# A change to a kernel

A Trainium2 kernel in Tile for eight cores. Each change is traced through the code before it is run; then its result is given, and at the end why.

## The reference

~~~python
import math
import jax, jax.numpy as jnp
from jax import lax
import numpy as np
D_MODEL = 2048
BATCH = 1
SEQ = 512
DEPTH = 1
CHUNK = 64
LEFT_CHUNKS = 8
BAND = LEFT_CHUNKS + 1
MIX_WIDTH = D_MODEL
ATTN_WIDTH = MIX_WIDTH // 2
POOL_WIDTH = MIX_WIDTH - ATTN_WIDTH
HEAD_DIM = 128
N_HEADS = ATTN_WIDTH // HEAD_DIM
REL_CLIP = 128
POOL_WINDOWS = (2, 4, 8, 16)
N_POOL_GROUPS = len(POOL_WINDOWS)
POOL_GROUP = POOL_WIDTH // N_POOL_GROUPS
IN_WIDTH = 3 * ATTN_WIDTH + POOL_WIDTH
D_FF = 5632
CONV_WIDTH = 3
NORM_EPS = 1e-6
kernel_name = "hybrid_chunked_attn_multiscale_pool_convffn"
def rms_norm(x, g):
    xf = x.astype(jnp.float32)
    y = xf * lax.rsqrt(jnp.mean(xf * xf, axis=-1, keepdims=True) + NORM_EPS)
    return (y * g.astype(jnp.float32)).astype(x.dtype)
def _band_bias_index():
    q_pos = np.arange(CHUNK) + LEFT_CHUNKS * CHUNK
    k_pos = np.arange(BAND * CHUNK)
    rel = np.clip(q_pos[:, None] - k_pos[None, :], -REL_CLIP, REL_CLIP)
    return (rel + REL_CLIP).astype(np.int32)
def chunked_attention(q, k, v, rel_bias):
    B, S, H, Dh = q.shape
    N = S // CHUNK
    qc = q.reshape(B, N, CHUNK, H, Dh)
    pad = ((0, 0), (LEFT_CHUNKS * CHUNK, 0), (0, 0), (0, 0))
    kc = jnp.pad(k, pad).reshape(B, N + LEFT_CHUNKS, CHUNK, H, Dh)
    vc = jnp.pad(v, pad).reshape(B, N + LEFT_CHUNKS, CHUNK, H, Dh)
    scale = 1.0 / math.sqrt(Dh)
    scores = jnp.concatenate(
        [jnp.einsum('bnqhd,bnkhd->bnhqk', qc, kc[:, j:j + N],
                    preferred_element_type=jnp.float32) for j in range(BAND)],
        axis=-1) * scale
    bias = rel_bias.astype(jnp.float32)[:, _band_bias_index()]
    scores = scores + bias[None, None]
    key_chunk = np.repeat(np.arange(BAND), CHUNK)
    valid = (jnp.arange(N)[:, None] + key_chunk[None, :]) >= LEFT_CHUNKS
    scores = jnp.where(valid[None, :, None, None, :], scores, jnp.float32(-1e30))
    probs = jax.nn.softmax(scores, axis=-1).astype(v.dtype)
    out = 0.0
    for j in range(BAND):
        out = out + jnp.einsum('bnhqk,bnkhd->bnqhd',
                               probs[..., j * CHUNK:(j + 1) * CHUNK], vc[:, j:j + N])
    return out.reshape(B, S, H, Dh)
def multiscale_pool(u, pool_w, pool_scale):
    B, S, _ = u.shape
    uf = u.astype(jnp.float32)
    cs = jnp.cumsum(uf, axis=1)
    pos_count = jnp.arange(1, S + 1, dtype=jnp.float32)
    groups = []
    for g, w in enumerate(POOL_WINDOWS):
        sl = slice(g * POOL_GROUP, (g + 1) * POOL_GROUP)
        csg = cs[..., sl]
        shifted = jnp.pad(csg, ((0, 0), (w, 0), (0, 0)))[:, :S]
        count = jnp.minimum(pos_count, jnp.float32(w))[None, :, None]
        groups.append((csg - shifted) / count - uf[..., sl])
    pooled = jnp.stack(groups, axis=2).astype(u.dtype)
    mixed = jnp.einsum('bsgc,gcd->bsgd', pooled, pool_w).reshape(B, S, POOL_WIDTH)
    return mixed * pool_scale
def causal_dwconv(u, conv_w, conv_b):
    S = u.shape[1]
    up = jnp.pad(u, ((0, 0), (CONV_WIDTH - 1, 0), (0, 0)))
    out = conv_b
    for t in range(CONV_WIDTH):
        out = out + up[:, t:t + S] * conv_w[t]
    return out
def setup_float32(seed: int = 0) -> dict:
    key = jax.random.key(0)
    ks = jax.random.split(key, 16)
    f32 = jnp.float32
    nrm = lambda k, shape, s: jax.random.normal(k, shape, f32) * s
    gain = lambda k, n: 1.0 + 0.02 * jax.random.normal(k, (DEPTH, n), f32)
    return {
        "x": nrm(ks[0], (BATCH, SEQ, D_MODEL), 1.0),
        "pre_mix_g": gain(ks[1], D_MODEL),
        "w_in": nrm(ks[2], (DEPTH, D_MODEL, IN_WIDTH), D_MODEL ** -0.5),
        "rel_bias": nrm(ks[3], (DEPTH, N_HEADS, 2 * REL_CLIP + 1), 0.1),
        "pool_w": nrm(ks[4], (DEPTH, N_POOL_GROUPS, POOL_GROUP, POOL_GROUP), POOL_GROUP ** -0.5),
        "pool_scale": gain(ks[5], POOL_WIDTH),
        "w_o": nrm(ks[6], (DEPTH, MIX_WIDTH, D_MODEL), MIX_WIDTH ** -0.5),
        "post_mix_g": gain(ks[7], D_MODEL),
        "pre_ffn_g": gain(ks[8], D_MODEL),
        "w_up": nrm(ks[9], (DEPTH, D_MODEL, 2 * D_FF), D_MODEL ** -0.5),
        "conv_w": nrm(ks[10], (DEPTH, CONV_WIDTH, 2 * D_FF), CONV_WIDTH ** -0.5),
        "conv_b": nrm(ks[11], (DEPTH, 2 * D_FF), 0.01),
        "w_down": nrm(ks[12], (DEPTH, D_FF, D_MODEL), D_FF ** -0.5),
        "post_ffn_g": gain(ks[13], D_MODEL),
    }
def reference_float32(x, pre_mix_g, w_in, rel_bias, pool_w, pool_scale, w_o, post_mix_g,
              pre_ffn_g, w_up, conv_w, conv_b, w_down, post_ffn_g):
    B, S, _ = x.shape
    for l in range(DEPTH):
        h = rms_norm(x, pre_mix_g[l])
        z = h @ w_in[l]
        q = z[..., :ATTN_WIDTH].reshape(B, S, N_HEADS, HEAD_DIM)
        k = z[..., ATTN_WIDTH:2 * ATTN_WIDTH].reshape(B, S, N_HEADS, HEAD_DIM)
        v = z[..., 2 * ATTN_WIDTH:3 * ATTN_WIDTH].reshape(B, S, N_HEADS, HEAD_DIM)
        u = z[..., 3 * ATTN_WIDTH:]
        a = chunked_attention(q, k, v, rel_bias[l]).reshape(B, S, ATTN_WIDTH)
        p = multiscale_pool(u, pool_w[l], pool_scale[l])
        m = jnp.concatenate([a, p], axis=-1) @ w_o[l]
        x = x + rms_norm(m, post_mix_g[l])
        h = rms_norm(x, pre_ffn_g[l])
        up = causal_dwconv(h @ w_up[l], conv_w[l], conv_b[l])
        y = (jax.nn.gelu(up[..., :D_FF], approximate=True) * up[..., D_FF:]) @ w_down[l]
        x = x + rms_norm(y, post_ffn_g[l])
    return x
_drawn_inputs = setup_float32
def setup_float32(seed=0):
    import zlib
    import numpy as np
    out = dict(_drawn_inputs(seed))
    spreads = {}
    factors = {'pre_mix_g': 3.249,
     'rel_bias': 5.425,
     'pool_scale': 3.342,
     'post_mix_g': 3.428,
     'pre_ffn_g': 3.434,
     'conv_b': 6.831,
     'post_ffn_g': 4.813}
    for name, (base, spread) in spreads.items():
        noise = np.random.default_rng([zlib.crc32(name.encode()), seed]).standard_normal(out[name].shape)
        drawn = base * np.exp(spread * noise) if base else spread * noise
        out[name] = __import__('jax').numpy.asarray(drawn.astype(out[name].dtype))
    for name, factor in factors.items():
        out[name] = (out[name] * factor).astype(out[name].dtype)
    return out
def setup_inputs():
    return {k: jnp.asarray(v).astype(jnp.bfloat16) for k, v in setup_float32(0).items()}
def reference(**inputs):
    out = reference_float32(**{k: v.astype(jnp.float32) for k, v in inputs.items()})
    return jax.tree.map(lambda v: v.astype(jnp.bfloat16), out)
~~~

## The kernel

This version passes the check below.

~~~python
import concourse.bass as bass
from concourse import mybir
from concourse.masks import make_identity
AF = mybir.ActivationFunctionType
OP = mybir.AluOpType
BF = mybir.dt.bfloat16
F32 = mybir.dt.float32
I32 = mybir.dt.int32
AX = mybir.AxisListType.X
GROUPS = [list(range(8))]
NT = 4
T = 128
D = 2048
FF = 5632
FC = 704
EPS = 1e-6
def input_shard_spec():
    c8 = ("core_a", "core_b", "hbm")
    return {
        "rel_bias": (None, c8, None),
        "w_o": (None, None, c8),
        "w_down": (None, None, c8),
        "post_mix_g": (None, c8),
        "pre_ffn_g": (None, c8),
        "post_ffn_g": (None, c8),
    }
def kernel(tc, ins, outs):
    nc = tc.nc
    out = outs[0]
    x = ins["x"]
    from contextlib import ExitStack
    with ExitStack() as es:
        cst = es.enter_context(tc.sbuf_pool(name="cst", bufs=1))
        wk = es.enter_context(tc.sbuf_pool(name="wk", bufs=2))
        dram = es.enter_context(tc.tile_pool(name="dram", bufs=1, space=bass.MemoryType.DRAM))
        pp = es.enter_context(tc.psum_pool(name="pp", bufs=1))
        def ps(tag, bufs, dt=F32, n=512):
            return pp.tile([128, n], dt, name=tag, tag=tag, bufs=bufs)
        from concourse.mybir import EngineType as ET
        es.enter_context(tc.manual_schedule(engines={ET.PE, ET.Activation, ET.DVE, ET.Pool, ET.SP}))
        xs = [cst.tile([128, D], BF, name=f"x{t}", tag=f"x{t}") for t in range(NT)]
        win = cst.tile([128, 16, 4, 128], BF, name="win", tag="win")
        xo = [cst.tile([128, 256], BF, name=f"xo{t}") for t in range(NT)]
        wo = cst.tile([128, 16, 256], BF, name="wo")
        wop = cst.tile([128, 8, 256], BF, name="wop")
        pwx = cst.tile([128, 2, 8, 256], BF, name="pwx", tag="actall1")
        wupa = cst.tile([128, 16, 2, 256], BF, name="wupa")
        wupb = cst.tile([128, 16, 2, 448], BF, name="wupb")
        wuph = cst.tile([128, 16, 2, 64], BF, name="wuph")
        wdn = cst.tile([128, 44, 256], BF, name="wdn")
        ga_r = cst.tile([16, 128], BF, name="ga_r")
        gb_r = cst.tile([10, 128], BF, name="gb_r")
        cr = cst.tile([8, FC], BF, name="cr")
        g1b = cst.tile([128, 256], BF, name="g1b")
        g3b = cst.tile([128, 256], BF, name="g3b")
        bx = cst.tile([1, 512], BF, name="bx")
        hk = cst.tile([128, 256], BF, name="hk")
        bxd = dram.tile([1, 512], BF, name="bxd")
        dss = [cst.tile([128, 1], F32, name=f"dss{t}") for t in range(NT)]
        zs = [cst.tile([128, 512], BF, name=f"z{t}") for t in range(NT)]
        qTs = [cst.tile([128, T], BF, name=f"qT{t}") for t in range(NT)]
        kT = cst.tile([128, NT * T], BF, name="kT")
        xTs = [cst.tile([128, 16, T], BF, name=f"xT{t}", tag=f"xT{t}") for t in range(NT)]
        apT = [cst.tile([128, 2, T], BF, name=f"apT{t}") for t in range(NT)]
        apall = [cst.tile([128, 8, 2, T], BF, name=f"apall{t}", tag=f"x{t}") for t in range(NT)]
        st = [cst.tile([128, 3], F32, name=f"st{t}") for t in range(NT)]
        stall = [cst.tile([128, 9, 3], F32, name=f"stall{t}") for t in range(NT)]
        mgs = [cst.tile([128, 256], F32, name=f"mg{t}") for t in range(NT)]
        h2s = [cst.tile([128, 2, T + 2], BF, name=f"h2s{t}") for t in range(NT)]
        h2all = [cst.tile([128, 8, 2, T + 2], BF, name=f"h2all{t}", tag=f"xT{t}" if t < 3 else "h2all3") for t in range(NT)]
        x2 = [cst.tile([128, 256], F32, name=f"x2_{t}") for t in range(NT)]
        acts = [cst.tile([128, 5, T], BF, name=f"acts{t}") for t in range(NT)]
        acth = [cst.tile([64, T], BF, name=f"acth{t}") for t in range(NT)]
        actall = [cst.tile([128, 8, 5, T], BF, name=f"actall{t}", tag=("win", "actall1")[t % 2]) for t in range(NT)]
        acthall = [cst.tile([128, 8, T], BF, name=f"acthall{t}", tag=f"acthall{t % 2}") for t in range(NT)]
        s2 = [cst.tile([128, 1], F32, name=f"s2_{t}") for t in range(NT)]
        s2all = [cst.tile([128, 9, 1], F32, name=f"s2all{t}") for t in range(NT)]
        osl = [cst.tile([128, 256], BF, name=f"osl{t}") for t in range(NT)]
        oall = [cst.tile([128, 8, 256], BF, name=f"oall{t}", tag=f"x{t}") for t in range(NT)]
        ident = cst.tile([128, 128], BF, name="ident")
        anti = cst.tile([128, 128], BF, name="anti")
        ones = cst.tile([1, 128], BF, name="ones")
        m1 = cst.tile([1, 128], BF, name="m1")
        m2 = cst.tile([1, 128], BF, name="m2")
        mhalf = cst.tile([128, 1], F32, name="mhalf")
        band = cst.tile([128, 3, 128], BF, name="band")
        gaT = cst.tile([128, 16], F32, name="gaT")
        gbT = cst.tile([128, 10], F32, name="gbT")
        prT = cst.tile([128, 40], F32, name="prT")
        prH = cst.tile([128, 4], F32, name="prH")
        rstds = [cst.tile([128, 1], F32, name=f"rstd{t}") for t in range(NT)]
        warm = cst.tile([1, 8], F32, name="warm")
        def load_x(t):
            nc.sync.dma_start(out=xs[t][:], in_=x[0, t * T:(t + 1) * T, :])
        nc.sync.dma_start(out=ga_r[:], in_=ins["pre_mix_g"][0, :].rearrange("(k p) -> k p", p=128))
        load_x(0)
        load_x(1)
        load_x(2)
        pid = nc.sync.partition_id()
        wsrc = ins["w_in"][0, :, :].rearrange("(k p) (s c) -> p k s c", p=128, s=4)
        for k0, k1 in ((0, 4), (4, 8), (8, 12), (12, 14), (14, 16)):
            for s in range(4):
                nc.sync.dma_start(out=win[:, k0:k1, s, :],
                                  in_=wsrc[:, k0:k1, s, bass.ds(pid * 128, 128)])
        load_x(3)
        nc.sync.dma_start(out=gb_r[0:2, :], in_=ins["pre_ffn_g"][0, :].rearrange("(k p) -> k p", p=128))
        nc.sync.dma_start(out=gb_r[2:10, :], in_=ins["pool_scale"][0, :].rearrange("(k p) -> k p", p=128))
        nc.sync.dma_start(out=cr[0:6, :], in_=ins["conv_w"][0].rearrange("t (v c) -> (t v) c", v=2)[:, bass.ds(pid * FC, FC)])
        nc.sync.dma_start(out=cr[6:8, :], in_=ins["conv_b"][0].rearrange("(v c) -> v c", v=2)[:, bass.ds(pid * FC, FC)])
        late = []
        def load(out, in_):
            d = nc.sync.dma_start(out=out, in_=in_)
            if len(late) >= 3:
                tc.add_manual_dep(d.ins, late[-3].ins.name,
                                  mybir.DependencyInfo(mybir.DependencyClass.Sync, mybir.DependencyReason.DATA),
                                  reason="keep the DMA queue short")
            late.append(d)
        pwsrc = ins["pool_w"][0].rearrange("g (h p) d -> p (g h) d", p=128)
        for b in range(2):
            load(pwx[:, 0, b * 4:b * 4 + 4, :], pwsrc[:, b * 4:b * 4 + 4, :])
        wosrc = ins["w_o"][0].rearrange("(k p) c -> p k c", p=128)
        for k0 in range(8, 16, 4):
            load(wo[:, k0:k0 + 4, :], wosrc[:, k0:k0 + 4, :])
        for k0 in range(0, 8, 4):
            load(wo[:, k0:k0 + 4, :], wosrc[:, k0:k0 + 4, :])
        load(g1b[:], ins["post_mix_g"][0:1, :].broadcast_to([128, 256]))
        for t in range(NT):
            load(xo[t][:], x[0, t * T:(t + 1) * T, bass.ds(pid * 256, 256)])
        usrc = ins["w_up"][0].rearrange("(k p) (v c) -> p k v c", p=128, v=2)
        for k0 in range(0, 16, 4):
            for v in range(2):
                load(wupa[:, k0:k0 + 4, v, :], usrc[:, k0:k0 + 4, v, bass.ds(pid * FC, 256)])
        for k0 in range(0, 16, 2):
            for v in range(2):
                load(wupb[:, k0:k0 + 2, v, :], usrc[:, k0:k0 + 2, v, bass.ds(pid * FC + 256, 448)])
        load(g3b[:], ins["post_ffn_g"][0:1, :].broadcast_to([128, 256]))
        wds = ins["w_down"][0]
        wdr = wds.rearrange("(r f) c -> r f c", r=8)
        for r in range(8):
            load(wdn[:, r * 5:(r + 1) * 5, :], wdr[r, 0:640, :].rearrange("(j p) c -> p j c", p=128))
        for h in range(2):
            load(wdn[h * 64:(h + 1) * 64, 40:44, :],
                 wds.rearrange("(q h f) c -> h f q c", q=4, h=2)[h, 640:704, :, :])
        nc.gpsimd.dma_start(out=bx[0:1, 0:257], in_=ins["rel_bias"][0, :, :])
        make_identity(nc, ident[:])
        nc.vector.memset(warm[:], 0.0)
        nc.scalar.activation(out=warm[:, 0:1], in_=warm[:, 1:2], func=AF.Exp)
        nc.gpsimd.memset(anti[:], 0.0)
        nc.gpsimd.affine_select(out=anti[:], in_=anti[:], compare_op=OP.not_equal, fill=1.0, base=-127,
                                pattern=[[1, 128]], channel_multiplier=1)
        lag_i = wk.tile([128, 2, 128], I32, name="lag_i", bufs=1)
        pos_i = wk.tile([128, 128], I32, name="pos_i", bufs=1)
        nc.gpsimd.iota(lag_i[:], pattern=[[128, 2], [1, 128]], base=0, channel_multiplier=-1)
        nc.gpsimd.iota(pos_i[:], pattern=[[1, 128]], base=1, channel_multiplier=0)
        nc.gpsimd.tensor_copy(out=bx[0:1, 257:512], in_=bx[0:1, 256:257].broadcast_to([1, 255]))
        nc.gpsimd.dma_start(out=bxd[:], in_=bx[:])
        bxa = bxd[:]
        nc.gpsimd.dma_start(out=hk[:], in_=bass.AP(bxa.tensor, bxa.offset + 1, [[1, 128], [1, 256]]))
        nc.vector.memset(mhalf[:], -0.5)
        nc.vector.memset(ones[:], 1.0)
        nc.vector.memset(m1[:], 0.0)
        nc.vector.memset(m1[:, 0:64], 1.0)
        nc.vector.memset(m2[:], 0.0)
        nc.vector.memset(m2[:, 64:128], -1e30)
        nc.vector.memset(h2s[0][:, :, 0:2], 0.0)
        wtab = wk.tile([128, 4], F32, name="wtab", bufs=1)
        for g, w in enumerate((2, 4, 8, 16)):
            nc.vector.memset(wtab[:, g:g + 1], float(w))
        for t in range(NT):
            nc.vector.memset(stall[t][:, 8, :], 0.0)
            nc.vector.memset(stall[t][:, 8, 0:1], EPS)
            nc.vector.memset(s2all[t][:, 8, :], EPS)
        pid_v = nc.vector.partition_id()
        def bands():
            wv = wk.tile([128, 1], F32, name="wv", bufs=1)
            wr = wk.tile([128, 1], F32, name="wr", bufs=1)
            lag = mgs[0][:].rearrange("p (b f) -> p b f", b=2)
            msk = mgs[1][:].rearrange("p (b f) -> p b f", b=2)
            pos = mgs[2][:, 0:128]
            nc.vector.tensor_copy(out=wv[:], in_=wtab[:, bass.ds(pid_v // 2, 1)])
            nc.vector.reciprocal(out=wr[:], in_=wv[:])
            nc.vector.tensor_copy(out=lag, in_=lag_i[:])
            nc.vector.tensor_copy(out=pos, in_=pos_i[:])
            nc.vector.tensor_scalar(out=msk, in0=lag, scalar1=wv[:], scalar2=None, op0=OP.is_lt)
            nc.vector.scalar_tensor_tensor(out=msk, in0=lag, scalar=0.0, in1=msk, op0=OP.is_ge, op1=OP.mult)
            nc.vector.tensor_scalar(out=pos, in0=pos, scalar1=wv[:], scalar2=None, op0=OP.min)
            nc.vector.reciprocal(out=pos, in_=pos)
            nc.vector.tensor_tensor(out=pos, in0=pos, in1=msk[:, 0, :], op=OP.mult)
            nc.vector.tensor_tensor(out=band[:, 0, :], in0=pos, in1=ident[:], op=OP.subtract)
            nc.vector.scalar_tensor_tensor(out=band[:, 1, :], in0=msk[:, 0, :], scalar=wr[:], in1=ident[:],
                                           op0=OP.mult, op1=OP.subtract)
            nc.vector.tensor_scalar(out=band[:, 2, :], in0=msk[:, 1, :], scalar1=wr[:], scalar2=None, op0=OP.mult)
        def rsqrt(y, v):
            nc.gpsimd.tensor_tensor(out=y, in0=v, in1=mhalf[:], op=OP.pow)
        class Sends:
            def __init__(self, stream, outs_):
                self.es = ExitStack()
                self.cc = self.es.enter_context(tc.collective(replica_groups=GROUPS, sems=len(outs_), stream=stream,
                                                              shared_outs=[d for o in outs_ for d in o]))
                self.free = list(self.cc.sems)
            def send(self, *pairs):
                sem = self.free.pop(0)
                tot = 0
                for d, s, p in pairs:
                    tot += self.cc.remote_dma_broadcast_einops(d, s, remote_sem=sem, repeat=p)
                self.cc.wait_inc(sem, tot, acquire=[d for d, _, _ in pairs])
            def close(self):
                assert not self.free
                self.es.close()
        def sumsq(t):
            nc.scalar.activation(out=wuph[:].rearrange("p k v c -> p (k v c)"), in_=xs[t][:], func=AF.Square, scale=float(D) ** -0.5, accum_out=dss[t][:])
        def rstd_a(t):
            nc.vector.tensor_scalar(out=dss[t][:], in0=dss[t][:], scalar1=EPS, scalar2=None, op0=OP.add)
            rsqrt(rstds[t][:], dss[t][:])
        def xpose(t, hh):
            tp = ps("tr", 2, BF, 1024)
            for k in range(8):
                nc.tensor.transpose(tp[:, k * 128:(k + 1) * 128],
                                    xs[t][:, (hh * 8 + k) * 128:(hh * 8 + k + 1) * 128], ident[:])
            nc.vector.tensor_tensor(out=xTs[t][:, hh * 8:(hh + 1) * 8, :],
                                    in0=tp[:].rearrange("p (k f) -> p k f", k=8),
                                    in1=gaT[:, hh * 8:(hh + 1) * 8].unsqueeze(2).broadcast_to([128, 8, 128]),
                                    op=OP.mult)
        def zmm(t, zp, ks):
            for k in ks:
                nc.tensor.matmul(zp[:], lhsT=xTs[t][:, k, :], rhs=win[:, k, :, :].rearrange("p s c -> p (s c)"),
                                 start=(k == 0), stop=(k == 15))
        def zevac(t, zp):
            nc.scalar.activation(out=zs[t][:], in_=zp[:], func=AF.Copy, scale=rstds[t][:])
        def qk(t):
            tq = ps("tr", 2, BF, 1024)
            nc.tensor.transpose(tq[:, 0:128], zs[t][:, 0:128], ident[:])
            nc.tensor.transpose(tq[:, 128:256], zs[t][:, 128:256], ident[:])
            nc.vector.tensor_scalar(out=qTs[t][:], in0=tq[:, 0:128], scalar1=128.0 ** -0.5, scalar2=None, op0=OP.mult)
            nc.vector.tensor_copy(out=kT[:, t * T:(t + 1) * T], in_=tq[:, 128:256])
        def scores(t):
            n = (t + 1) * T
            sp = ps("big", 3)
            nc.tensor.matmul(sp[:, 0:n], lhsT=qTs[t][:], rhs=kT[:, 0:n], start=True, stop=False)
            if t >= 1:
                nc.tensor.matmul(sp[:, (t - 1) * T:t * T], lhsT=hk[:, 128:256], rhs=anti[:], start=False, stop=False)
            if t >= 2:
                nc.tensor.matmul(sp[:, 0:(t - 1) * T], lhsT=ones[:], rhs=bx[0:1, 256:256 + (t - 1) * T],
                                 start=False, stop=False)
            nc.tensor.matmul(sp[:, t * T:n], lhsT=m1[:], rhs=m2[:], start=False, stop=False)
            nc.tensor.matmul(sp[:, t * T:n], lhsT=hk[:, 0:128], rhs=anti[:], start=False, stop=True)
            return sp
        def softmax(t, sp):
            n = (t + 1) * T
            nmx = wk.tile([128, 1], F32, name="nmx")
            nc.vector.reduce_max(out=nmx[:], in_=sp[:, 0:n], axis=AX, negate=True)
            pr = wk.tile([128, 512], BF, name="pr", bufs=3)
            ssum = wk.tile([128, 1], F32, name="ssum", bufs=3)
            nc.scalar.activation(out=pr[:, 0:n], in_=sp[:, 0:n], func=AF.Exp, bias=nmx[:], accum_out=ssum[:])
            return pr, ssum
        def normp(t, pr, ssum):
            n = (t + 1) * T
            nc.vector.reciprocal(out=ssum[:], in_=ssum[:])
            nc.vector.tensor_scalar(out=pr[:, 0:n], in0=pr[:, 0:n], scalar1=ssum[:], scalar2=None, op0=OP.mult)
        def pv(t, pr):
            n = (t + 1) * T
            tp = ps("tr", 2, BF, 1024)
            for j in range(t + 1):
                nc.tensor.transpose(tp[:, j * T:(j + 1) * T], pr[:, j * T:(j + 1) * T], ident[:])
            pT = wk.tile([128, 512], BF, name="pT")
            nc.vector.tensor_copy(out=pT[:, 0:n], in_=tp[:, 0:n])
            return pT
        def pv2(t, pT):
            op = ps("acc", 3)
            for j in range(t + 1):
                nc.tensor.matmul(op[:, 0:128], lhsT=zs[j][:, 256:384], rhs=pT[:, j * T:(j + 1) * T],
                                 start=(j == 0), stop=(j == t))
            nc.scalar.copy(out=apT[t][:, 0, :], in_=op[:, 0:128])
        def pooled(t):
            op = ps("acc", 3)
            nc.tensor.matmul(op[:, 0:T], lhsT=zs[t][:, 384:512], rhs=band[:, 0 if t == 0 else 1, :], start=True,
                             stop=(t == 0))
            if t:
                nc.tensor.matmul(op[:, 0:T], lhsT=zs[t - 1][:, 384:512], rhs=band[:, 2, :], start=False, stop=True)
            nc.scalar.copy(out=apT[t][:, 1, :], in_=op[:, 0:T])
        def pool_t(i):
            tp = ps("tr", 2, BF, 1024)
            for q in range(4):
                b = i * 4 + q
                for h in range(2):
                    nc.tensor.transpose(tp[:, q * 256 + h * 128:q * 256 + (h + 1) * 128],
                                        pwx[:, 0, (b // 2) * 2 + h, (b % 2) * 128:(b % 2 + 1) * 128], ident[:])
            for q in range(4):
                b = i * 4 + q
                nc.scalar.activation(out=pwx[:, 1, b, :], in_=tp[:, q * 256:(q + 1) * 256], func=AF.Copy,
                                     scale=gbT[:, 2 + b:3 + b])
        def pool_o(g):
            op = ps("big", 3)
            for h in range(2):
                for dh in range(2):
                    nc.tensor.matmul(op[:, h * 256:(h + 1) * 256], lhsT=pwx[:, 1, g * 2 + dh, h * 128:(h + 1) * 128],
                                     rhs=wo[:, 8 + g * 2 + dh, :], start=(dh == 0), stop=(dh == 1))
            nc.vector.tensor_copy(out=wop[:, g * 2:g * 2 + 2, :], in_=op[:].rearrange("p (h c) -> p h c", h=2))
        def params():
            tp = ps("tr", 2, BF, 1024)
            for j in range(5):
                nc.tensor.transpose(tp[:, j * 8:(j + 1) * 8], cr[:, j * 128:(j + 1) * 128], ident[0:8, 0:8])
            nc.tensor.transpose(tp[0:64, 40:48], cr[:, 640:704], ident[0:8, 0:8])
            nc.tensor.transpose(tp[:, 48:58], gb_r[:], ident[0:10, 0:10])
            nc.vector.tensor_copy(out=gbT[:], in_=tp[:, 48:58])
            nc.vector.tensor_copy(out=prT[:], in_=tp[:, 0:40])
            hv = tp[0:64, 40:48].rearrange("p (i v) -> p i v", v=2)
            for v in range(2):
                nc.vector.tensor_copy(out=prH[v * 64:(v + 1) * 64, :], in_=hv[:, :, v])
        def mix(t):
            mp = ps("acc", 3)
            for r in range(8):
                nc.tensor.matmul(mp[:, 0:256], lhsT=apall[t][:, r, 0, :], rhs=wo[:, r, :], start=(r == 0), stop=False)
                nc.tensor.matmul(mp[:, 0:256], lhsT=apall[t][:, r, 1, :], rhs=wop[:, r, :], start=False, stop=(r == 7))
            junk = wk.tile([128, 256], BF, name="junka")
            junkb = wk.tile([128, 256], BF, name="junkb")
            nc.vector.tensor_tensor(out=mgs[t][:], in0=mp[:, 0:256], in1=g1b[:], op=OP.mult)
            nc.scalar.activation(out=junk[:], in_=mp[:, 0:256], func=AF.Square, scale=float(D) ** -0.5,
                                 accum_out=st[t][:, 0:1])
            nc.vector.scalar_tensor_tensor(out=junkb[:], in0=mgs[t][:], scalar=2.0 / D, in1=xo[t][:], op0=OP.mult,
                                           op1=OP.mult, accum_out=st[t][:, 1:2])
            junkc = wk.tile([128, 256], BF, name="junka")
            nc.scalar.activation(out=junkc[:], in_=mgs[t][:], func=AF.Square, scale=float(D) ** -0.5,
                                 accum_out=st[t][:, 2:3])
        def h2calc(t):
            sm = wk.tile([128, 3], F32, name="sm")
            nc.vector.tensor_reduce(out=sm[:], in_=stall[t][:].rearrange("p r s -> p s r"), axis=AX, op=OP.add)
            r1 = wk.tile([128, 1], F32, name="r1")
            rsqrt(r1[:], sm[:, 0:1])
            q = wk.tile([128, 1], F32, name="q")
            nc.gpsimd.tensor_scalar(out=q[:], in0=sm[:, 2:3], scalar1=r1[:], scalar2=sm[:, 1:2], op0=OP.mult, op1=OP.add)
            v2 = wk.tile([128, 1], F32, name="vc")
            nc.gpsimd.tensor_scalar(out=v2[:], in0=q[:], scalar1=r1[:], scalar2=dss[t][:], op0=OP.mult, op1=OP.add)
            r2 = wk.tile([128, 1], F32, name="r2")
            rsqrt(r2[:], v2[:])
            nc.vector.scalar_tensor_tensor(out=x2[t][:], in0=mgs[t][:], scalar=r1[:], in1=xo[t][:], op0=OP.mult,
                                           op1=OP.add)
            h2 = wk.tile([128, 256], BF, name="h2")
            nc.vector.tensor_scalar(out=h2[:], in0=x2[t][:], scalar1=r2[:], scalar2=None, op0=OP.mult)
            return h2
        def h2send(t, h2):
            tp = ps("tr", 2, BF, 1024)
            for j in range(2):
                nc.tensor.transpose(tp[:, j * 128:(j + 1) * 128], h2[:, j * 128:(j + 1) * 128], ident[:])
            nc.scalar.activation(out=h2s[t][:, 0, 2:T + 2], in_=tp[:, 0:128], func=AF.Copy, scale=gbT[:, 0:1])
            nc.vector.tensor_scalar(out=h2s[t][:, 1, 2:T + 2], in0=tp[:, 128:256], scalar1=gbT[:, 1:2], scalar2=None,
                                    op0=OP.mult)
            if t:
                nc.vector.tensor_copy(out=h2s[t][:, :, 0:2], in_=h2s[t - 1][:, :, T:T + 2])
            B.send((h2all[t][:], h2s[t][:], "R p j f -> S p R j f"))
        def conv(up, col, dst):
            nc.scalar.activation(out=dst, in_=up[:, 2:T + 2], func=AF.Identity, scale=col(2), bias=col(3))
            nc.vector.scalar_tensor_tensor(out=dst, in0=up[:, 1:T + 1], scalar=col(1), in1=dst, op0=OP.mult, op1=OP.add)
            nc.vector.scalar_tensor_tensor(out=dst, in0=up[:, 0:T], scalar=col(0), in1=dst, op0=OP.mult, op1=OP.add)
        def up_lhsT(k, v, j):
            if j < 2:
                return wupa[:, k, v, j * 128:(j + 1) * 128]
            return wupb[:, k, v, (j - 2) * 128:(j - 1) * 128]
        def up_mm(t, lhs):
            hv = h2all[t][:].rearrange("p r j f -> p (r j) f")
            u = ps("acc", 3)
            for k in range(16):
                nc.tensor.matmul(u[:, 0:T + 2], lhsT=lhs(k), rhs=hv[:, k, :], start=(k == 0), stop=(k == 15))
            return u
        def up_pair(t, j):
            cs = []
            for v in range(2):
                u = up_mm(t, lambda k: up_lhsT(k, v, j))
                c = wk.tile([128, T], F32, name=f"cv{v}", bufs=2)
                conv(u, lambda i: prT[:, j * 8 + i * 2 + v:j * 8 + i * 2 + v + 1], c[:])
                cs.append(c)
            g = wk.tile([128, T], F32, name="gel", bufs=2)
            nc.scalar.activation(out=g[:], in_=cs[0][:], func=AF.Gelu_apprx_tanh)
            nc.vector.tensor_tensor(out=acts[t][:, j, :], in0=g[:], in1=cs[1][:], op=OP.mult)
        def up_half(t):
            u = up_mm(t, lambda k: wuph[:, k, :, :].rearrange("p v c -> p (v c)"))
            c = wk.tile([128, T], F32, name="cvh", bufs=2)
            conv(u, lambda i: prH[:, i:i + 1], c[:])
            g = wk.tile([64, T], F32, name="gelh", bufs=2)
            nc.scalar.activation(out=g[:], in_=c[0:64, :], func=AF.Gelu_apprx_tanh)
            vv = wk.tile([64, T], F32, name="vvh", bufs=2)
            nc.scalar.copy(out=vv[:], in_=c[64:128, :])
            nc.vector.tensor_tensor(out=acth[t][:], in0=g[:], in1=vv[:], op=OP.mult)
        def act_outs(t):
            return [actall[t][:], acthall[t][0:64, :, :]]
        def o_outs(t):
            return [[s2all[t][:, 0:8, :]], [oall[t][:]]]
        def send_act(B, t):
            B.send((actall[t][:], acts[t][:], "R p j f -> S p R j f"),
                   (acthall[t][0:64, :, :], acth[t][:], "R p f -> S p R f"))
        def merge_half(t):
            nc.vector.tensor_copy(out=acthall[t][64:128, 0::2, :], in_=acthall[t][0:64, 1::2, :])
        ygs = {}
        def down(B, t):
            yp = ps("acc", 3)
            for r in range(8):
                for j in range(5):
                    nc.tensor.matmul(yp[:, 0:256], lhsT=actall[t][:, r, j, :], rhs=wdn[:, r * 5 + j, :],
                                     start=(r == 0 and j == 0), stop=False)
            for q in range(4):
                nc.tensor.matmul(yp[:, 0:256], lhsT=acthall[t][:, 2 * q, :], rhs=wdn[:, 40 + q, :], start=False,
                                 stop=(q == 3))
            junk = wk.tile([128, 256], BF, name="junka")
            nc.scalar.activation(out=junk[:], in_=yp[:, 0:256], func=AF.Square, scale=float(D) ** -0.5,
                                 accum_out=s2[t][:])
            yg = wk.tile([128, 256], F32, name="yg")
            nc.vector.tensor_tensor(out=yg[:], in0=yp[:, 0:256], in1=g3b[:], op=OP.mult)
            ygs[t] = yg
            B.send((s2all[t][:, 0:8, :], s2[t][:], "R p s -> S p R s"))
        def finish(B, t):
            sm = wk.tile([128, 1], F32, name="sm2")
            nc.vector.tensor_reduce(out=sm[:], in_=s2all[t][:].rearrange("p r s -> p s r"), axis=AX, op=OP.add)
            r3 = wk.tile([128, 1], F32, name="r3")
            rsqrt(r3[:], sm[:])
            nc.vector.scalar_tensor_tensor(out=osl[t][:], in0=ygs[t][:], scalar=r3[:], in1=x2[t][:], op0=OP.mult,
                                           op1=OP.add)
            B.send((oall[t][:], osl[t][:], "R p f -> S p R f"))
            nc.sync.dma_start(out=out[0, t * T:(t + 1) * T, :], in_=oall[t][:].rearrange("p r f -> p (r f)"))
        tp = ps("tr", 2, BF, 1024)
        nc.tensor.transpose(tp[:, 0:16], ga_r[:], ident[0:16, 0:16])
        nc.vector.tensor_copy(out=gaT[:], in_=tp[:, 0:16])
        for t in range(3):
            sumsq(t)
            xpose(t, 0)
            xpose(t, 1)
        for t in range(3):
            rstd_a(t)
        bands()
        zps = [ps("big", 3) for _ in range(3)]
        for k0, k1 in ((0, 4), (4, 8), (8, 12), (12, 14)):
            for t in range(3):
                zmm(t, zps[t], range(k0, k1))
        zmm(0, zps[0], range(14, 16))
        zevac(0, zps[0])
        zmm(1, zps[1], range(14, 16))
        zevac(1, zps[1])
        zmm(2, zps[2], range(14, 16))
        qk(0)
        zevac(2, zps[2])
        sp0 = scores(0)
        qk(1)
        s0 = softmax(0, sp0)
        pooled(0)
        sp1 = scores(1)
        qk(2)
        normp(0, *s0)
        s1 = softmax(1, sp1)
        pT0 = pv(0, s0[0])
        sp2 = scores(2)
        pv2(0, pT0)
        B = Sends("a", [[apall[t][:]] for t in range(NT)] + [[stall[t][:, 0:8, :]] for t in range(NT)]
                  + [[h2all[t][:]] for t in range(NT)])
        def send_ap(t):
            B.send((apall[t][:], apT[t][:], "R p j f -> S p R j f"))
        def send_st(t):
            B.send((stall[t][:, 0:8, :], st[t][:], "R p s -> S p R s"))
        send_ap(0)
        params()
        pooled(1)
        normp(1, *s1)
        s2_ = softmax(2, sp2)
        pT1 = pv(1, s1[0])
        pool_t(0)
        pooled(2)
        pv2(1, pT1)
        send_ap(1)
        normp(2, *s2_)
        pool_t(1)
        pT2 = pv(2, s2_[0])
        pool_o(0)
        pool_o(1)
        pv2(2, pT2)
        send_ap(2)
        sumsq(3)
        xpose(3, 0)
        pool_o(2)
        xpose(3, 1)
        pool_o(3)
        rstd_a(3)
        mix(0)
        send_st(0)
        zp3 = ps("big", 3)
        zmm(3, zp3, range(0, 8))
        mix(1)
        send_st(1)
        zmm(3, zp3, range(8, 16))
        zevac(3, zp3)
        mix(2)
        send_st(2)
        qk(3)
        h20 = h2calc(0)
        sp3 = scores(3)
        s3 = softmax(3, sp3)
        pooled(3)
        normp(3, *s3)
        h21 = h2calc(1)
        h2send(0, h20)
        pT3 = pv(3, s3[0])
        pv2(3, pT3)
        nc.scalar.activation(out=warm[:, 0:1], in_=warm[:, 1:2], func=AF.Gelu_apprx_tanh)
        send_ap(3)
        h22 = h2calc(2)
        h2send(1, h21)
        up_pair(0, 0)
        h2send(2, h22)
        up_pair(0, 1)
        mix(3)
        send_st(3)
        up_pair(1, 0)
        up_pair(1, 1)
        h23 = h2calc(3)
        up_pair(2, 0)
        h2send(3, h23)
        B.close()
        up_pair(2, 1)
        up_pair(3, 0)
        up_pair(3, 1)
        nc.vector.tensor_copy(out=wuph[:], in_=wupb[:, :, :, 384:448])
        for j in range(2, 5):
            up_pair(0, j)
        up_half(0)
        B3 = Sends("c", [act_outs(0), act_outs(1)] + o_outs(0))
        send_act(B3, 0)
        for j in range(2, 5):
            up_pair(1, j)
        merge_half(0)
        up_half(1)
        send_act(B3, 1)
        down(B3, 0)
        for j in range(2, 5):
            up_pair(2, j)
            if j == 3:
                finish(B3, 0)
                B3.close()
        merge_half(1)
        up_half(2)
        B4 = Sends("d", [act_outs(2)] + o_outs(1))
        send_act(B4, 2)
        down(B4, 1)
        for j in range(2, 5):
            up_pair(3, j)
            if j == 3:
                finish(B4, 1)
                B4.close()
        merge_half(2)
        up_half(3)
        B5 = Sends("e", [act_outs(3)] + o_outs(2) + o_outs(3))
        send_act(B5, 3)
        down(B5, 2)
        merge_half(3)
        finish(B5, 2)
        down(B5, 3)
        finish(B5, 3)
        B5.close()
~~~

## The check

Each version is built for the chip and then run in the instruction-level simulator with its race detector on. The run must end, and the outputs must be finite and agree with the reference within bounds. A version can fail by a data race, a semaphore race, a deadlock, NaN or inf, wrong values, a read of memory that it has not written, or a refusal by the build. The simulator fills memory that was never written with NaN and refuses most reads of bytes that still belong to an earlier tile. Tile gives a tile its slot at its first write; tiles of one tag take their slots in the order in which the code first writes them, while other ready work may be reordered; a deadlock over slots is found when the kernel is built.

## Change 1, to the kernel above

~~~diff
--- before.py
+++ after.py
@@ -40,13 +40,13 @@
         es.enter_context(tc.manual_schedule(engines={ET.PE, ET.Activation, ET.DVE, ET.Pool, ET.SP}))
         xs = [cst.tile([128, D], BF, name=f"x{t}", tag=f"x{t}") for t in range(NT)]
         win = cst.tile([128, 16, 4, 128], BF, name="win", tag="win")
-        xo = [cst.tile([128, 256], BF, name=f"xo{t}") for t in range(NT)]
+        xoa = cst.tile([128, NT, 256], BF, name="xoa")
+        xo = [xoa[:, t, :] for t in range(NT)]
         wo = cst.tile([128, 16, 256], BF, name="wo")
         wop = cst.tile([128, 8, 256], BF, name="wop")
         pwx = cst.tile([128, 2, 8, 256], BF, name="pwx", tag="actall1")
         wupa = cst.tile([128, 16, 2, 256], BF, name="wupa")
         wupb = cst.tile([128, 16, 2, 448], BF, name="wupb")
-        wuph = cst.tile([128, 16, 2, 64], BF, name="wuph")
         wdn = cst.tile([128, 44, 256], BF, name="wdn")
         ga_r = cst.tile([16, 128], BF, name="ga_r")
         gb_r = cst.tile([10, 128], BF, name="gb_r")
@@ -62,7 +62,8 @@
         kT = cst.tile([128, NT * T], BF, name="kT")
         xTs = [cst.tile([128, 16, T], BF, name=f"xT{t}", tag=f"xT{t}") for t in range(NT)]
         apT = [cst.tile([128, 2, T], BF, name=f"apT{t}") for t in range(NT)]
-        apall = [cst.tile([128, 8, 2, T], BF, name=f"apall{t}", tag=f"x{t}") for t in range(NT)]
+        apall = [cst.tile([128, 8, 2, T], BF, name=f"apall{t}", tag=f"x{t}" if t < 3 else "apall3") for t in range(NT)]
+        wuph = cst.tile([128, 16, 2, 64], BF, name="wuph", tag="apall3")
         st = [cst.tile([128, 3], F32, name=f"st{t}") for t in range(NT)]
         stall = [cst.tile([128, 9, 3], F32, name=f"stall{t}") for t in range(NT)]
         mgs = [cst.tile([128, 256], F32, name=f"mg{t}") for t in range(NT)]
@@ -118,14 +119,14 @@
         pwsrc = ins["pool_w"][0].rearrange("g (h p) d -> p (g h) d", p=128)
         for b in range(2):
             load(pwx[:, 0, b * 4:b * 4 + 4, :], pwsrc[:, b * 4:b * 4 + 4, :])
+        nc.sync.dma_start(out=xoa[:], in_=x[0].rearrange("(t p) c -> p t c", p=128)[:, :, bass.ds(pid * 256, 256)])
+        nc.sync.dma_start(out=g1b[:], in_=ins["post_mix_g"][0:1, :].broadcast_to([128, 256]))
+        nc.sync.dma_start(out=g3b[:], in_=ins["post_ffn_g"][0:1, :].broadcast_to([128, 256]))
         wosrc = ins["w_o"][0].rearrange("(k p) c -> p k c", p=128)
         for k0 in range(8, 16, 4):
             load(wo[:, k0:k0 + 4, :], wosrc[:, k0:k0 + 4, :])
         for k0 in range(0, 8, 4):
             load(wo[:, k0:k0 + 4, :], wosrc[:, k0:k0 + 4, :])
-        load(g1b[:], ins["post_mix_g"][0:1, :].broadcast_to([128, 256]))
-        for t in range(NT):
-            load(xo[t][:], x[0, t * T:(t + 1) * T, bass.ds(pid * 256, 256)])
         usrc = ins["w_up"][0].rearrange("(k p) (v c) -> p k v c", p=128, v=2)
         for k0 in range(0, 16, 4):
             for v in range(2):
@@ -133,7 +134,6 @@
         for k0 in range(0, 16, 2):
             for v in range(2):
                 load(wupb[:, k0:k0 + 2, v, :], usrc[:, k0:k0 + 2, v, bass.ds(pid * FC + 256, 448)])
-        load(g3b[:], ins["post_ffn_g"][0:1, :].broadcast_to([128, 256]))
         wds = ins["w_down"][0]
         wdr = wds.rearrange("(r f) c -> r f c", r=8)
         for r in range(8):
@@ -208,7 +208,7 @@
                 assert not self.free
                 self.es.close()
         def sumsq(t):
-            nc.scalar.activation(out=wuph[:].rearrange("p k v c -> p (k v c)"), in_=xs[t][:], func=AF.Square, scale=float(D) ** -0.5, accum_out=dss[t][:])
+            nc.scalar.activation(out=wdn[:, 0:8, :].rearrange("p k c -> p (k c)"), in_=xs[t][:], func=AF.Square, scale=float(D) ** -0.5, accum_out=dss[t][:])
         def rstd_a(t):
             nc.vector.tensor_scalar(out=dss[t][:], in0=dss[t][:], scalar1=EPS, scalar2=None, op0=OP.add)
             rsqrt(rstds[t][:], dss[t][:])
@@ -317,7 +317,7 @@
             nc.vector.tensor_tensor(out=mgs[t][:], in0=mp[:, 0:256], in1=g1b[:], op=OP.mult)
             nc.scalar.activation(out=junk[:], in_=mp[:, 0:256], func=AF.Square, scale=float(D) ** -0.5,
                                  accum_out=st[t][:, 0:1])
-            nc.vector.scalar_tensor_tensor(out=junkb[:], in0=mgs[t][:], scalar=2.0 / D, in1=xo[t][:], op0=OP.mult,
+            nc.vector.scalar_tensor_tensor(out=junkb[:], in0=mgs[t][:], scalar=2.0 / D, in1=xo[t], op0=OP.mult,
                                            op1=OP.mult, accum_out=st[t][:, 1:2])
             junkc = wk.tile([128, 256], BF, name="junka")
             nc.scalar.activation(out=junkc[:], in_=mgs[t][:], func=AF.Square, scale=float(D) ** -0.5,
@@ -333,7 +333,7 @@
             nc.gpsimd.tensor_scalar(out=v2[:], in0=q[:], scalar1=r1[:], scalar2=dss[t][:], op0=OP.mult, op1=OP.add)
             r2 = wk.tile([128, 1], F32, name="r2")
             rsqrt(r2[:], v2[:])
-            nc.vector.scalar_tensor_tensor(out=x2[t][:], in0=mgs[t][:], scalar=r1[:], in1=xo[t][:], op0=OP.mult,
+            nc.vector.scalar_tensor_tensor(out=x2[t][:], in0=mgs[t][:], scalar=r1[:], in1=xo[t], op0=OP.mult,
                                            op1=OP.add)
             h2 = wk.tile([128, 256], BF, name="h2")
             nc.vector.tensor_scalar(out=h2[:], in0=x2[t][:], scalar1=r2[:], scalar2=None, op0=OP.mult)
~~~

### Trace

1. Hunks in order.
   - `xoa` [128, NT, 256] BF replaces four `xo{t}` tiles. `xo[t]` becomes an access pattern `xoa[:, t, :]`. The separate `wuph` declaration goes.
   - `apall[3]` moves from tag `x3` to new tag `apall3`. `wuph` [128,16,2,64] is declared with tag `apall3`, in pool `cst`, bufs=1.
   - One DMA fills `xoa`. It and the `g1b` and `g3b` DMAs are issued plainly, after the `pwx` loads, outside the `late` chain.
   - The old `g1b`, `xo[t]` and `g3b` loads are removed.
   - `sumsq` sends its elementwise result to `wdn[:, 0:8, :]` instead of `wuph`.
   - `mix` and `h2calc` read `xo[t]` instead of `xo[t][:]`.

2. Hunk 1, the shape and content of `xoa`. Four tiles of 256 x 2 = 512 bytes become one of 2048 bytes. The source `x[0].rearrange("(t p) c -> p t c", p=128)[:, :, bass.ds(pid * 256, 256)]` has shape [128, 4, 256]; entry (p, t, c) is x row t*128+p, column pid*256+c. The old load for t=2 put row 256+p at the same columns into `xo[2]`, so `xoa[:, 2, :]` holds the same values. The partition is dim 0 on the SBUF side, and the middle dim steps 256 elements inside the row, which is the form the Trainium skill requires. Readers `mix(t)` and `h2calc(t)` come later in the code than the DMA, so Tile orders each read after the write. With `xo[t]` already an access pattern, dropping `[:]` leaves a [128,256] operand. This closes.

3. Hunk 2, tag `apall3`. Bytes: `apall[3]` is 8*2*128*2 = 4096; `wuph` is 16*2*64*2 = 4096. The old `wuph` slot was 4096 too, and tag `x3` is still needed by `xs[3]` at 4096 bytes. The space total does not grow.
   Which tenant is first? `apall[3]` is written by `send_ap(3)`. The only remaining writer of `wuph` is `nc.vector.tensor_copy(out=wuph[:], in_=wupb[:, :, :, 384:448])`, after `B.close()` and `up_pair(3, 1)`. The order is `apall[3]`, then `wuph`.
   Could a slot cycle arise? The last reader of `apall[3]` is `mix(3)`, coded before `B.close()`. The `wuph` copy waits for that read, and `mix(3)` waits for nothing that `wuph` produces. No cycle.
   Could a late remote write of `apall[3]` land on `wuph`? `mix(3)` reads all eight r slices after `wait_inc(sem, tot, acquire=...)`, so every peer's data has arrived before the release. Closed.

4. Tag `x3` now runs `xs[3]`, then `oall[3]`. `xs[3]` is last read by `sumsq(3)` and `xpose(3, 1)`; `oall[3]` is first written no earlier than the opening of `B5`, near the end. Closed.

5. Hunk 3, the moved DMAs. `g1b` and `g3b` are [128,256], each from a row sharded to 256 columns by `input_shard_spec`, broadcast over partitions as a source, which the Trainium skill allows ("A source may repeat"). They have one writer each, before `mix(0)` and `down(B3, 0)`. Leaving `late` removes only pacing: `late[-3]` now links the remaining loads among themselves, each to an earlier one, so no backward edge appears.

6. Hunk 5, `sumsq`. The output is `wdn[:, 0:8, :].rearrange("p k c -> p (k c)")`, 8*256 = 2048 elements, equal to `xs[t]`'s 2048. It is bf16 in SBUF written by ScalarE: legal. The shape closes; ownership is the next question.

7. Who else writes `wdn[:, 0:8, :]`, and in what order? The loads are
   `for r in range(8): load(wdn[:, r * 5:(r + 1) * 5, :], ...)`.
   r=0 writes chunks 0 to 4, r=1 writes 5 to 9, r=7 writes 35 to 39, and the h loop writes 40 to 43. These are traced at the top of the kernel body. The calls `sumsq(0)`, `sumsq(1)`, `sumsq(2)` come in `for t in range(3): sumsq(t)` far below, and `sumsq(3)` comes after `send_ap(2)`. In code order, then, the weights are written first and the squares second.
   Might the loads still land after the squares, as scratch use would want? Tile records write-after-write from code order: `sumsq(0)` overlaps the r=0 and r=1 loads on chunks 0 to 7, so it waits for both and then overwrites. The semaphore fixes the order, so this is neither a race nor schedule-dependent.

8. Is there any later write that restores those chunks? After `sumsq(3)`, a search for writers of `wdn` finds none: `down` only reads `rhs=wdn[:, r * 5 + j, :]` and `wdn[:, 40 + q, :]`. The former scratch `wuph` was different: the copy from `wupb` overwrote all of it before `up_half(0)` read it. `wdn` has no such refill.

9. Does the new wait make a cycle? `sumsq(0)` on ScalarE now waits for the `wdn` r=0 and r=1 DMAs on SP. Ahead of them in the SP queue are loads into `xs`, `win`, `ga_r`, `gb_r`, `cr`, `pwx`, `xoa`, `g1b`, `g3b`, `wo`, `wupa` and `wupb`. Each is the first tenant of its slot (`win` of tag `win`, `pwx` of `actall1`), and each `late` edge points to another load. None waits for ScalarE. The loads complete, `sumsq(0)` starts late, and the run continues. No deadlock, only lost overlap.

10. What values result? After `sumsq(3)`, `wdn[p, k, c]` for k = 0..7 holds x[384+p, k*256+c]^2 / 2048, since `scale=float(D) ** -0.5` precedes the square. These are finite, about 0.0005 on average. `accum_out=dss[t]` is still right, so `rstds` and everything up to `acts` are unaffected.
    In `down(t)`: r=0, j=0 reads chunk 0 (junk); r=0, j=4 chunk 4 (junk); r=1, j=0..2 chunks 5 to 7 (junk); r=1, j=3 chunk 8 (true); r=7, j=4 chunk 39 (true). So 8*128 = 1024 of the 5632 rows of w_down are replaced, about 18 percent, on each core and for each t.

11. How large is the error? True w_down entries have spread 5632^-0.5, about 0.0133. Losing 18 percent of the summed terms gives y a relative error near sqrt(0.18), about 0.43, with a smaller addition from the squares. `down` multiplies y by `g3b`, around 4.8, and `finish` rescales it by y's own rms, so the error is on the order of 2 per output element, against values of a few units. That is far beyond bf16 rounding.

12. Other signals before the final comparison: `wdn` is entirely written, so no NaN or unwritten read; all tiles are live under their own names; accesses to `wdn` are ordered by Tile. Nothing else in the diff stops the run earlier.

13. Weighing: the tag sharing, the merged `xoa` load and the moved DMAs all close. The one fault is certain on every schedule: `sumsq` overwrites the already loaded `wdn[:, 0:8, :]`, and `down` multiplies by squares of x. The forecast is a run that ends with finite but wrong outputs.

Verdict before the run: it gives wrong values (chance of passing: 3 in 100).

### Result

The version gave wrong values.

~~~text
AssertionError: relative error 3.508553e-01 > 2e-2
assert 0.3508553359347743 < 0.02
~~~

## Trying a fix

Steps 7, 8 and 10 found this fault. The relative error of 3.508553e-01 against the bound 2e-2 is the finite error predicted from `sumsq` writing `wdn[:, 0:8, :]` after its loads. The repair needs local scratch of 2048 elements whose contents are dead or later refilled; `pwx` supplies it.

~~~diff
--- before.py
+++ after.py
@@ -209,5 +209,5 @@
                 self.es.close()
         def sumsq(t):
-            nc.scalar.activation(out=wdn[:, 0:8, :].rearrange("p k c -> p (k c)"), in_=xs[t][:], func=AF.Square, scale=float(D) ** -0.5, accum_out=dss[t][:])
+            nc.scalar.activation(out=pwx[:, 0 if t == 3 else 1, :, :].rearrange("p k c -> p (k c)"), in_=xs[t][:], func=AF.Square, scale=float(D) ** -0.5, accum_out=dss[t][:])
         def rstd_a(t):
             nc.vector.tensor_scalar(out=dss[t][:], in0=dss[t][:], scalar1=EPS, scalar2=None, op0=OP.add)
~~~

For t = 0 to 2 the squares fill `pwx[:, 1]`, which `pool_t(0)` and `pool_t(1)` rewrite whole before `pool_o` reads it. For t = 3 they fill `pwx[:, 0]`, last read by `pool_t(1)`. Each half holds 8*256 = 2048 elements and no space is added. `pwx` stays live until `pool_o(3)` anyway, and `actall[1]` comes later. The remaining risk is a second fault hidden by wrong `wdn`, which seems small. Chance of passing: 94 in 100.

The patched version passed the check.

The run confirms that the patched version ends with values within the bound; it was not run on a chip. The patch cures the fault, because the squares no longer touch `wdn`. It keeps every part of the change except the choice of `wdn` as scratch, and it orders the writes of `pool_t` after `sumsq(0)` to `sumsq(2)`, and `sumsq(3)` after the transposes of `pool_t(1)`. For t = 0 to 2, `wop` could serve too, since `pool_o` later writes all of it.

## Why change 1 failed

The deciding rule is Tile's write order: of two overlapping writes, the one later in the code lands last, however early the scratch is meant to be used. It comes from the code and the framework, and the cause is fixed by tracing. Before the change the scratch was `wuph`, which the copy from `wupb` refilled entirely before `up_half(0)`. A chip would be harmed too: the same ordered writes leave the same wrong weights there (not run).

The trace in hindsight. Step 7 decided it, with step 8 confirming that nothing refills the chunks. The counts in step 10 hold, and the estimate of step 11, near 0.43, is of the size of the measured error.

Step 9 holds: none of the loads it lists waits for ScalarE, and neither do the `wdn` loads that `sumsq(0)` waited on, so there was no deadlock.

The failing run settles that the version ends and stays finite, as steps 9 and 12 held. The patched version keeps the shared tag `apall3`, the merged `xoa` load and the moved gain loads unchanged and passes, so the closures of steps 2 to 5 stand in the simulator as a group; no run tested one of them alone.

To carry over. When scratch output is moved onto a tile that holds loaded data, check that the real data is written after the last scratch write in code order, and that this later write refills all that the scratch covered, unless nothing reads those bytes again.
